# A change to a kernel

A Trainium2 kernel in raw Bass for eight cores. Each change is traced through the code before it is run; then its result is given, and at the end why.

## The inputs

From the reference program:

~~~python
D_MODEL = 1024
BATCH = 4
SEQ = 8192
DEPTH = 1
DEC_BATCH = 32
DEC_SEQ = 64
PAST_LEN = 1024
CHUNK = 64
D_POOL = D_MODEL // 2
POOL_WINDOWS = (2, 4, 8, 16)
N_POOL_GROUPS = 4
POOL_GROUP = D_POOL // N_POOL_GROUPS
POOL_STATE = 15
D_SGU = D_MODEL // 2
N_SGU_GROUPS = 4
SGU_GROUP = D_SGU // N_SGU_GROUPS
SGU_CHUNK = 128
D_IN = 2 * D_POOL + 3 * D_SGU + 2 * D_MODEL
EPS = 1e-6
kernel_name = "pool_sgu_gated_stream_encoder"
def setup_inputs(seed: int = 0) -> dict:
    key = jax.random.key(seed)
    ks = jax.random.split(key, 16)
    f32 = jnp.float32
    def nrm(k, shape, scale):
        return scale * jax.random.normal(k, shape, f32)
    return {
        "x_prompt": nrm(ks[0], (BATCH, SEQ, D_MODEL), 1.0),
        "x_sample": nrm(ks[1], (DEC_BATCH, DEC_SEQ, D_MODEL), 1.0),
        "cache_pool": nrm(ks[2], (DEPTH, DEC_BATCH, POOL_STATE, D_POOL), 1.0),
        "norm_g": 1.0 + nrm(ks[3], (DEPTH, D_MODEL), 0.05),
        "w_in": nrm(ks[4], (DEPTH, D_MODEL, D_IN), D_MODEL ** -0.5),
        "w_pool": nrm(ks[5], (DEPTH, N_POOL_GROUPS, POOL_GROUP, POOL_GROUP), POOL_GROUP ** -0.5),
        "pool_scale": 1.0 + nrm(ks[6], (DEPTH, D_POOL), 0.1),
        "ln_g": 1.0 + nrm(ks[7], (DEPTH, D_SGU), 0.05),
        "ln_b": nrm(ks[8], (DEPTH, D_SGU), 0.02),
        "w_s": nrm(ks[9], (DEPTH, N_SGU_GROUPS, SGU_CHUNK, SGU_CHUNK), SGU_CHUNK ** -0.5),
        "b_s": 1.0 + nrm(ks[10], (DEPTH, N_SGU_GROUPS, SGU_CHUNK), 0.1),
        "w_a": nrm(ks[11], (DEPTH, D_POOL, D_MODEL), D_POOL ** -0.5),
        "w_b": nrm(ks[12], (DEPTH, D_SGU, D_MODEL), D_SGU ** -0.5),
        "w_o": nrm(ks[13], (DEPTH, D_MODEL, D_MODEL), D_MODEL ** -0.5),
        "final_g": 1.0 + nrm(ks[14], (D_MODEL,), 0.05),
    }
~~~

## The kernel

This version passes the check below. Parts that the changes do not touch are left out, as marked.

~~~python
import numpy as np
from contextlib import ExitStack
import concourse.bass as bass
import concourse.mybir as mybir
from concourse.bass_utils import run_bass_kernel_spmd
F32 = mybir.dt.float32
BF16 = mybir.dt.bfloat16
ALU = mybir.AluOpType
AF = mybir.ActivationFunctionType
P = 128
D = 1024
DIN = 4608
DP = 512
TP = 512
TS = 256
H = 16
EPS = 1e-6
WINDOWS = (2, 4, 8, 16)
NPS = 8
NTMP = 10
NX = 5
C_A, C_GA, C_U, C_V, C_GB, C_RA, C_RB = 0, 512, 1024, 1536, 2048, 2560, 3584
class _Op:
    __slots__ = ("eng", "emit", "deps", "token", "is_dma", "name", "needed")
class Sched:
    ENGS = ("pe", "act", "dve", "pool", "sp")
    def __init__(self, nc, stack):
# ... lines 28 to 31 left out
        self.eng_sem = {e: stack.enter_context(nc.semaphore("prog_" + e)) for e in ("pe", "act", "dve", "pool")}
# ... lines 33 to 35 left out
    def _dma_sem(self, name):
        if name not in self.dma_sems:
            self.dma_sems[name] = self.stack.enter_context(self.nc.semaphore("dma_" + name))
            self.dma_cnt[name] = 0
        return self.dma_sems[name]
    def add(self, eng, emit, reads=(), writes=(), dma=None, name=""):
        op = _Op()
        op.eng, op.emit, op.name = eng, emit, name
        op.is_dma = dma is not None
        op.needed = False
        op.token = None
        deps = []
        for k in reads:
            w = self.last_writer.get(k)
            if w is not None:
                deps.append((w, "raw"))
        for k in writes:
            w = self.last_writer.get(k)
            if w is not None:
                deps.append((w, "waw"))
            for r in self.readers.get(k, ()):
                deps.append((r, "war"))
        for k in reads:
            self.readers.setdefault(k, []).append(op)
        for k in writes:
            self.last_writer[k] = op
            self.readers[k] = []
        final = []
        seen = set()
        for d, kind in deps:
            if d is op or id(d) in seen:
                continue
            if (not op.is_dma) and (not d.is_dma) and d.eng == eng == "pe":
                continue
            seen.add(id(d))
            final.append(d)
            d.needed = True
        op.deps = final
        if op.is_dma:
            sem = self._dma_sem(dma)
            self.dma_cnt[dma] += 16
            op.token = (sem, self.dma_cnt[dma])
        self.ops[eng].append(op)
        return op
# ... lines 80 to 101 left out
class Tile:
    def __init__(self, sample, row0, first, last_prompt):
        self.sample = sample
        self.row0 = row0
        self.first = first
        self.last_prompt = last_prompt
        self.T = TS if sample else TP
        self.ns = self.T // P
        self.n32 = []
def build_program(NT):
    nc = bass.Bass("TRN2", target_bir_lowering=False)
    def din(name, shape):
        return nc.dram_tensor(name, list(shape), F32, kind="ExternalInput").ap()
    def dout(name, shape):
        return nc.dram_tensor(name, list(shape), F32, kind="ExternalOutput").ap()
    xp_d = din("xp", [NT * TP, D])
    xh_d = din("xh", [H, D])
    xs_d = din("xs", [TS, D])
    cp_d = din("cp", [60, DP])
    cols_d = din("vecs", [P, 13])
    ident_d = din("ident", [P, P])
    ng_d = din("norm_g", [1, D])
    win_d = din("w_in", [18, P, 2048])
    wpool_d = din("w_pool", [4, P, P])
    lng_d = din("ln_g", [1, DP])
    lnb_d = din("ln_b", [1, DP])
    wst_d = din("w_s", [P, 4, P])
    bs_d = din("b_s", [1, DP])
    wa_d = din("w_a", [4, P, 1024])
    wb_d = din("w_b", [4, P, 1024])
    wo_d = din("w_o", [2, P, 4096])
    fg_d = din("final_g", [1, D])
    yp_d = dout("yp", [NT * TP, D])
    ys_d = dout("ys", [TS, D])
    spp_d = dout("spp", [15, DP])
    sps_d = dout("sps", [60, DP])
# ... lines 138 to 140 left out
    NTT = len(tiles)
    with ExitStack() as st:
        def sb(name, shape, dt):
            return st.enter_context(nc.sbuf_tensor(name, list(shape), dt))
        Win = sb("Win", [P, 18, 8, 256], BF16)
        Wa = sb("Wa", [P, 4, 4, 256], BF16)
        Wb = sb("Wb", [P, 4, 4, 256], BF16)
        Wof = sb("Wo", [P, 4096], F32)
        Wo = Wof[:, :].bitcast(BF16).rearrange("p (h k n) -> p h k n", h=2, k=8)
        Wp = sb("Wp", [P, 4, P], BF16)
        WTp = sb("WTp", [P, 4, P], BF16)
        WTs = sb("WTs", [P, 4, P], BF16)
        g_row = sb("g_row", [P, D], F32)
        fg_row = sb("fg_row", [P, D], F32)
        B2 = sb("B2", [P, 4, P], F32)
        identf = sb("identf", [P, P], F32)
        identb = sb("identb", [P, P], BF16)
        ones = sb("ones", [P, P], F32)
        cols = sb("cols", [P, 16], F32)
        row0 = sb("row0", [1, DP], F32)
        invc = sb("invc", [P, 4, H], F32)
        tmpc = sb("tmpc", [P, H], F32)
        carry = sb("carry", [P, 4, H], F32)
        tails = sb("tails", [P, 4, 64], F32)
        stats = sb("stats", [P, 256], F32)
        xr = [sb("xr%d" % i, [P, D], F32) for i in range(NX)]
        xn = [sb("xn%d" % i, [P, D], BF16) for i in range(2)]
        junk = sb("junk", [P, D], BF16)
        hTf = [sb("hT%d" % i, [P, 8 * TP], BF16) for i in range(2)]
        hTh = sb("hTh", [P, 8, H], BF16)
        tmp = [sb("tmp%d" % i, [P, H + TP], F32) for i in range(NTMP)]
        pa = [sb("pa%d" % i, [P, TP], BF16) for i in range(2)]
        fa = sb("fa", [P, 4, TP], BF16)
        n_buf = sb("n_buf", [P, 4 * DP], BF16)
        s_bf = sb("s_bf", [P, 4, TP], BF16)
        mgf = sb("mg", [P, 2048], F32)
        mg = mgf[:, :].bitcast(BF16).rearrange("p (a b) -> p a b", a=8)
        kx = {}
        ps = [st.enter_context(nc.psum_tensor("ps%d" % i, [P, 512], F32)) for i in range(NPS)]
        S = Sched(nc, st)
        v_ = lambda ap, a: ap.rearrange("p (a b) -> p a b", a=a)
        for ti, t in enumerate(tiles):
            t.b = b = ti % 2
            if t.sample:
                assert b == 1
                t.hT = v_(hTf[1][:, 0:8 * TS], 8)
# ... lines 187 to 205 left out
        kmg = [("mg", j) for j in range(8)]
        def mg_scratch(i):
            return mgf[:, i * 512:(i + 1) * 512], kmg[2 * i:2 * i + 2]
# ... lines 209 to 214 left out
        def take(kind, n):
            k = ctr[kind] % n
            ctr[kind] += 1
            return k
        def stat(n=1):
            slot = take("stat", 32)
            return stats[:, slot * 8:slot * 8 + n], ("stat", slot)
        def next_ps():
            k = take("ps", NPS)
            return ps[k], ("ps", k)
        def next_tmp():
            k = take("tmp", NTMP)
            return tmp[k], ("tmp", k)
        def dma(eng, out, in_, reads, writes, sem, name=""):
            if sem[0] in "cw":
                ctr["uniq"] += 1
                sem = "%s_%d" % (sem, ctr["uniq"])
            return S.add(eng, lambda e, o=out, i=in_: e.dma_start(out=o, in_=i), reads=reads, writes=writes,
                         dma=sem, name=name)
        out_ops = []
        def load_x_sub(t, s, after=()):
            k = take("x", NX)
            kx.setdefault(k, (xr[k], ("x", k)))
            src = (xs_d if t.sample else xp_d)[t.row0 + s * P:t.row0 + (s + 1) * P, :]
            dma("sp", xr[k][:, :], src, list(after), [("x", k)], "x%d" % k, "loadx")
            return k
        def load_block(W, src, key, i, after=()):
            sizes = W.shape[2] * W.shape[3]
            dma("pool", W[:, i, :, :].rearrange("p k n -> p (k n)"), src[i, :, 0:sizes], [],
                [(key, i)] + list(after), "w", key)
        def load_win(c0):
            load_block(Win, win_d, "Win", c0 // 256)
        def win_w(kc, c0):
            return Win[:, c0 // 256, kc, c0 % 256:c0 % 256 + P]
        def quarter(W, kc, j):
            return W[:, j // 2, kc, (j % 2) * P:(j % 2) * P + P]
        def rsqrt_chain(src, pre_scale, rd, nparts=P):
            tt, ktt = stat()
            rs, krs = stat()
            S.add("pool", lambda e: e.tensor_scalar(out=tt[0:nparts, :], in0=src, scalar1=pre_scale, scalar2=EPS,
                                                    op0=ALU.mult, op1=ALU.add), rd, [ktt])
            S.add("pool", lambda e: e.tensor_tensor(out=rs[0:nparts, :], in0=tt[0:nparts, :],
                                                    in1=neghalf[0:nparts, :], op=ALU.pow),
                  [ktt, "neghalf"], [krs])
            return rs, krs
        def prep_square(k, nparts=P):
            ss, kss = stat()
            buf, kb = kx[k]
            S.add("act", lambda e: e.activation(out=junk[0:nparts, :], in_=buf[0:nparts, :], func=AF.Square,
                                                accum_out=ss[0:nparts, :]), [kb], [kss, "junk"])
            rs, krs = rsqrt_chain(ss[0:nparts, :], 1.0 / D, [kss], nparts)
            return k, rs, krs, nparts
        def prep_scale(pk):
            k, rs, krs, nparts = pk
            buf, kb = kx[k]
            xi = take("xn", 2)
            S.add("dve", lambda e: e.scalar_tensor_tensor(
                out=xn[xi][0:nparts, :], in0=buf[0:nparts, :], scalar=rs[0:nparts, :],
                in1=g_row[0:nparts, :], op0=ALU.mult, op1=ALU.mult), [kb, krs, "g_row"], [("xn", xi)])
            return xi
        def bfview(bank):
            return bank[:, :].bitcast(BF16).rearrange("p (k t) -> p k t", k=8)
        def transpose_pe(xi, dst, kdst, n=P):
            bank, bk = next_ps()
            ptv = bfview(bank)
            def tr(e):
                ins = None
                for kc in range(8):
                    ins = e.transpose(out=ptv[:, kc, 0:n], in_=xn[xi][0:n, kc * P:(kc + 1) * P],
                                      identity=identb[0:n, 0:n])
                return ins
            S.add("pe", tr, [("xn", xi), "identb"], [bk])
            return lambda: S.add("act", lambda e: e.activation(out=dst, in_=ptv[:, :, 0:n], func=AF.Copy), [bk],
                                 [kdst])
        def transpose_dma(xi, t, s):
            extra = k_shared if tiles.index(t) == 3 else []
            S.add("sp", lambda e: e.dma_start_transpose(out=t.hT[:, :, s * P:(s + 1) * P], in_=xn[xi][:, :]),
                  reads=[("xn", xi)], writes=[t.khT[s]] + [k for k in extra if k != t.khT[s]],
                  dma="tr%d%d" % (t.b, s), name="xpose")
        def group(cols_n, mms, rk):
            bank, bk = next_ps()
            n = len(mms)
            def mm(e):
                ins = None
                for i, (l, r) in enumerate(mms):
                    ins = e.matmul(out=bank[:, 0:cols_n], lhsT=l, rhs=r, start=(i == 0), stop=(i == n - 1))
                return ins
            S.add("pe", mm, rk, [bk])
            return bank, bk
        def win_group(t, c0):
            return group(t.T, [(win_w(kc, c0), t.hT[:, kc, :]) for kc in range(8)],
                         [("Win", c0 // 256)] + t.khT)
        def v_mm(t, s):
            return group(512, [(t.hT[:, kc, s * P:(s + 1) * P], Win[:, C_V // 256:C_V // 256 + 2, kc, :])
                               for kc in range(8)],
                         [("Win", C_V // 256), ("Win", C_V // 256 + 1), t.khT[s]])
        def v_half(t, s, h, bank, bk):
            i = C_V // 256 + h
            def mm(e):
                ins = None
                for kc in range(8):
                    ins = e.matmul(out=bank[:, h * 256:(h + 1) * 256], lhsT=t.hT[:, kc, s * P:(s + 1) * P],
                                   rhs=Win[:, i, kc, :], start=(kc == 0), stop=(kc == 7))
                return ins
            S.add("pe", mm, [("Win", i), t.khT[s]], [bk])
        def v_norm(t, s, bank, bk):
            st6, k6 = stat(6)
            mv, kmv = stat(2)
            nmr, knm = stat()
            S.add("dve", lambda e: e.bn_stats(out=st6, in_=bank[:, :]), [bk], [k6])
            S.add("dve", lambda e: e.bn_aggr(out=mv, in_=st6), [k6], [kmv])
            rstd, krs = rsqrt_chain(mv[:, 1:2], 1.0, [kmv])
            S.add("pool", lambda e: e.tensor_scalar(out=nmr, in0=mv[:, 0:1], scalar1=rstd, scalar2=-1.0,
                                                    op0=ALU.mult, op1=ALU.mult), [kmv, krs], [knm])
            S.add("act", lambda e: e.activation(out=t.n[:, s, :], in_=bank[:, :], func=AF.Identity,
                                                scale=rstd, bias=nmr), [bk, krs, knm], [t.kn[s]])
            if t.sample:
                n32, kn32 = Wof[:, s * DP:(s + 1) * DP], ("wo_n", s)
                S.add("act", lambda e: e.activation(out=n32, in_=bank[:, :], func=AF.Identity,
                                                    scale=rstd, bias=nmr), [bk, krs, knm, "wo_x"], [kn32])
                t.n32.append((s, n32, kn32))
        lnr = Wof[:, 2048:3072]
        def v_rows_out(t):
            for s, n32, kn32 in t.n32:
                S.add("pool", lambda e, n32=n32: e.tensor_tensor(out=n32, in0=n32, in1=lnr[:, 0:DP],
                                                                 op=ALU.mult), [kn32, "wo_g"], [kn32])
                S.add("pool", lambda e, n32=n32: e.tensor_tensor(out=n32, in0=n32, in1=lnr[:, DP:2 * DP],
                                                                 op=ALU.add), [kn32, "wo_b"], [kn32])
                out_ops.append(dma("sp", sv_d[s * P:(s + 1) * P, :], n32, [kn32], [], "sv%d" % s))
        def tv(buf, lo, hi, sample):
            if sample:
                return buf[:, 0:320].rearrange("p (s l) -> p s l", s=4)[:, :, lo:hi]
            return buf[:, lo:hi]
        def a_group(t, g):
            sl, ksl = next_tmp()
            L = 80 if t.sample else H + TP
# ... lines 351 to 365 left out
            for i in range(g + 1):
# ... lines 367 to 369 left out
                S.add("dve", lambda e, dst=dst, src=src, lo=lo, k=k: e.tensor_tensor(
                    out=tv(dst, lo, L, t.sample), in0=tv(src, lo, L, t.sample), in1=tv(src, lo - k, L - k, t.sample),
                    op=ALU.add), [ksrc], [kdst])
                src, ksrc = dst, kdst
            pi = take("pa", 2)
            pav = pa[pi][:, 0:t.T]
            outv = pav.rearrange("p (s l) -> p s l", s=4) if t.sample else pav
            S.add("dve", lambda e: e.scalar_tensor_tensor(
                out=outv, in0=tv(src, H, L, t.sample), scalar=1.0 / w, in1=tv(sl, H, L, t.sample),
                op0=ALU.mult, op1=ALU.subtract), [ksrc, ksl], [("pa", pi)])
            if t.first:
                S.add("dve", lambda e: e.tensor_tensor(out=tmpc[:, :], in0=src[:, H:2 * H], in1=invc[:, g, :],
                                                       op=ALU.mult), [ksrc, "invc"], ["tmpc"])
                S.add("dve", lambda e: e.tensor_tensor(out=pav[:, 0:H], in0=tmpc[:, :], in1=sl[:, H:2 * H],
                                                       op=ALU.subtract), ["tmpc", ksl], [("pa", pi)])
            if t.sample:
                S.add("dve", lambda e: e.tensor_copy(out=tg, in_=tv(sl, L - H, L, True)), [ksl], [("tails", g)])
            else:
                S.add("dve", lambda e: e.tensor_copy(out=carry[:, g, :], in_=sl[:, TP:TP + H]), [ksl],
                      [("carry", g)])
            return g, pi, sg, ksg
        def a_finish(t, ag):
            g, pi, sg, ksg = ag
            bank, bk = group(t.T, [(Wp[:, g, :], pa[pi][:, 0:t.T])], ["Wp", ("pa", pi)])
            S.add("dve", lambda e: e.scalar_tensor_tensor(
                out=t.fa[:, g, :], in0=bank[:, 0:t.T], scalar=psc_col(g), in1=sg[:, 0:t.T],
                op0=ALU.mult, op1=ALU.mult), [bk, "cols", ksg], [t.kfa[g]])
        def gb_group(t, g):
            bank, bk = win_group(t, C_GB + g * P)
            sg, ksg = next_tmp()
            S.add("act", lambda e: e.activation(out=sg[:, 0:t.T], in_=bank[:, 0:t.T], func=AF.Silu), [bk], [ksg])
            bank2, bk2 = win_group(t, C_U + g * P)
            S.add("dve", lambda e: e.tensor_tensor(out=sg[:, 0:t.T], in0=bank2[:, 0:t.T], in1=sg[:, 0:t.T],
                                                   op=ALU.mult), [bk2, ksg], [ksg])
            return g, sg, ksg
        def z_group(t, gg):
            g, sg, ksg = gg
            bank, bk = next_ps()
            WT = WTs if t.sample else WTp
            def mm(e):
                ins = None
                for s in range(t.ns):
                    ins = e.matmul(out=bank[:, s * P:(s + 1) * P], lhsT=t.n[:, s, g * P:(g + 1) * P],
                                   rhs=WT[:, g, :], start=True, stop=True)
                return ins
            S.add("pe", mm, ["WTs" if t.sample else "WTp"] + t.kn, [bk])
            z, kz = next_tmp()
            if t.sample:
                zv = z[:, 0:TS].rearrange("p (s i) -> p s i", s=4)
                bv = bank[:, 0:TS].rearrange("p (s i) -> p s i", s=4)
                b2 = B2[:, g:g + 1, 0:64].broadcast_to([P, 4, 64])
            else:
                zv = z[:, 0:TP].rearrange("p (s i) -> p s i", s=4)
                bv = bank[:, :].rearrange("p (s i) -> p s i", s=4)
                b2 = B2[:, g:g + 1, :].broadcast_to([P, 4, P])
            S.add("dve", lambda e: e.scalar_tensor_tensor(out=zv, in0=bv, scalar=lng_col(g), in1=b2,
                                                          op0=ALU.mult, op1=ALU.add),
                  [bk, "cols", "B2"], [kz])
            S.add("dve", lambda e: e.tensor_tensor(out=t.s[:, g, :], in0=z[:, 0:t.T], in1=sg[:, 0:t.T],
                                                   op=ALU.mult), [kz, ksg], [t.ks[g]])
        def merge_block(t, j, mid=()):
            T = t.T
            ba, ka = win_group(t, C_RA + j * P)
            sa, ksa = next_tmp()
            S.add("act", lambda e: e.activation(out=sa[:, 0:T], in_=ba[:, 0:T], func=AF.Sigmoid), [ka], [ksa])
            bb, kb = win_group(t, C_RB + j * P)
            sbt, ksb = next_tmp()
            S.add("act", lambda e: e.activation(out=sbt[:, 0:T], in_=bb[:, 0:T], func=AF.Sigmoid), [kb], [ksb])
            for x in mid:
                a_finish(*x)
            ya, kya = group(T, [(quarter(Wa, kc, j), t.fa[:, kc, :]) for kc in range(4)],
                            [("Wa", j // 2)] + t.kfa)
            S.add("dve", lambda e: e.tensor_tensor(out=sa[:, 0:T], in0=ya[:, 0:T], in1=sa[:, 0:T], op=ALU.mult),
                  [kya, ksa], [ksa])
            yb, kyb = group(T, [(quarter(Wb, kc, j), t.s[:, kc, :]) for kc in range(4)],
                            [("Wb", j // 2)] + t.ks)
            S.add("dve", lambda e: e.tensor_tensor(out=sbt[:, 0:T], in0=yb[:, 0:T], in1=sbt[:, 0:T], op=ALU.mult),
                  [kyb, ksb], [ksb])
            S.add("dve", lambda e: e.tensor_tensor(out=t.mg[:, j, :], in0=sa[:, 0:T], in1=sbt[:, 0:T], op=ALU.add),
                  [ksa, ksb], [t.kmg[j]])
# ... lines 450 to 471 left out
        def out_finish(t, o):
# ... lines 473 to 477 left out
            out_ops.append(dma("sp", dst, xr[xk][:, :], [("x", xk)], [], "y%d" % xk, "store"))
        def stage_O(t, xks, last, then=None):
            pend = None
            for s in range(t.ns):
# ... lines 482 to 487 left out
            out_finish(t, pend)
        def state_rows(src, kread, n, outs):
            bank, bk = next_ps()
            def tr(e):
                ins = None
                for g in range(4):
                    ins = e.transpose(out=bank[0:n, g * P:(g + 1) * P], in_=src[:, g, :], identity=identf[:, :])
                return ins
            S.add("pe", tr, kread + ["identf"], [bk])
            sl, ksl = next_tmp()
            S.add("act", lambda e: e.activation(out=sl[0:n, 0:512], in_=bank[0:n, :], func=AF.Copy), [bk], [ksl])
            for i, (r0, dst) in enumerate(outs):
                out_ops.append(dma("sp", dst, sl[r0:r0 + 15, 0:512], [ksl], [], "st%d_%d" % (n, i), "state"))
        cpt = Wof[0:64, 3072:3584]
        def load_tails():
            S.add("dve", lambda e: e.memset(cpt, 0.0), [], ["wo_c"])
            for sg in range(4):
                dma("sp", cpt[sg * H + 1:(sg + 1) * H, :], cp_d[sg * 15:(sg + 1) * 15, :], ["wo_c"],
                    [("cpt", sg)], "c", "cp")
        def spread_tails():
            bank, bk = next_ps()
            def tr(e):
                ins = None
                for g in range(4):
                    ins = e.transpose(out=bank[:, g * 64:(g + 1) * 64], in_=cpt[:, g * P:(g + 1) * P],
                                      identity=identf[0:64, 0:64])
                return ins
            S.add("pe", tr, ["wo_c", "identf"] + [("cpt", sg) for sg in range(4)], [bk])
            S.add("act", lambda e: e.activation(out=tails[:, :, :], in_=bank[:, 0:256].rearrange(
                "p (g l) -> p g l", g=4), func=AF.Copy), [bk], [("tails", g) for g in range(4)])
        WT32, kW32 = mg_scratch(0)
        WS32, kS32 = mg_scratch(1)
        v4 = lambda ap: ap.rearrange("p (g i) -> p g i", g=4)
        WT32v, WS32v = v4(WT32), v4(WS32)
        def load_spatial(eng):
            dma(eng, WT32v[0:64, :, :], wst_d[0:64, :, :], kW32, ["WT0"], "c")
            dma(eng, WT32v[64:128, :, 64:128], wst_d[64:128, :, 64:128], kW32, ["WT1"], "c")
        def load_spatial_s(eng):
            dma(eng, WS32v[0:64, :, 0:64], wst_d[0:64, :, 0:64], kS32, ["WS0"], "c")
            dma(eng, WS32v[64:128, :, 64:128], wst_d[0:64, :, 0:64], kS32, ["WS1"], "c")
        def spread_bs():
            bank, bk = next_ps()
            S.add("pe", lambda e: e.matmul(out=bank[:, :], lhsT=ones[0:1, :], rhs=row0[0:1, :],
                                           start=True, stop=True), ["row0", "ones"], [bk])
            S.add("dve", lambda e: e.tensor_copy(out=B2.rearrange("p g i -> p (g i)"), in_=bank[:, :]), [bk], ["B2"])
        def setup_spatial():
            S.add("act", lambda e: e.activation(out=WTp.rearrange("p g i -> p (g i)"), in_=WT32, func=AF.Copy),
                  kW32 + ["WT0", "WT1"], ["WTp"])
            S.add("act", lambda e: e.activation(out=WTs.rearrange("p g i -> p (g i)"), in_=WS32, func=AF.Copy),
                  kS32 + ["WS0", "WS1"], ["WTs"])
            bank2, bk2 = next_ps()
            S.add("pe", lambda e: e.matmul(out=bank2[:, :], lhsT=ones[:, :], rhs=WT32, start=True, stop=True),
                  kW32 + ["WT0", "WT1", "ones"], [bk2])
            for g in range(4):
                S.add("dve", lambda e, g=g: e.scalar_tensor_tensor(
                    out=B2[:, g, :], in0=bank2[:, g * P:(g + 1) * P], scalar=lnb_col(g), in1=B2[:, g, :],
                    op0=ALU.mult, op1=ALU.add), [bk2, "cols", "B2"], ["B2"])
        def invc_steps():
            S.add("dve", lambda e: e.memset(invc[:, :, :], 0.0), [], ["invc"])
            for g, w in enumerate(WINDOWS):
                for i in range(w - 1):
                    S.add("dve", lambda e, g=g, i=i, w=w: e.memset(invc[:, g, i:i + 1], 1.0 / (i + 1) - 1.0 / w),
                          [], ["invc"])
        def make_invc():
            for g, w in enumerate(WINDOWS):
                S.add("dve", lambda e, g=g, w=w: e.tensor_scalar(
                    out=invc[:, g, :], in0=invc[:, g, :], scalar1=first_col, scalar2=1.0 / w,
                    op0=ALU.mult, op1=ALU.add), ["cols"], ["invc"])
        t0, t1 = tiles[0], tiles[1]
        dma("act", g_row[:, :], ng_d.partition_broadcast(P), [], ["g_row"], "c")
        x0 = [load_x_sub(t0, 0)]
        load_win(C_V)
        load_win(C_V + 256)
        dma("act", identf[:, :], ident_d[:, :], [], ["identf"], "c")
        dma("act", row0[:, :], bs_d[:, :], [], ["row0"], "c")
        dma("act", cols[:, 0:13], cols_d[:, :], [], ["cols"], "c")
        S.add("dve", lambda e: e.memset(ones[:, :], 1.0), [], ["ones"])
        S.add("dve", lambda e: e.memset(neghalf, -0.5), [], ["neghalf"])
        warm, kwarm = stat()
        S.add("act", lambda e: e.activation(out=warm, in_=ones[:, 0:1], func=AF.Square), ["ones"], [kwarm])
        S.add("dve", lambda e: e.memset(WT32v[64:128, :, 0:64], 0.0), [], kW32)
        S.add("dve", lambda e: e.memset(WS32, 0.0), [], kS32)
        load_spatial("act")
        x0 += [load_x_sub(t0, s) for s in range(1, 4)]
        xsk = [load_x_sub(t1, 0)]
        kx["s1"] = (Wof[:, 0:1024], "wo_x")
        kx["h"] = (Wof[:, 1024:2048], "wo_h")
        dma("sp", kx["h"][0][0:H, :], xh_d[:, :], [], ["wo_h"], "c", "loadxh")
        dma("sp", kx["s1"][0], xs_d[P:2 * P, :], [], ["wo_x"], "c", "loadx")
        load_spatial_s("sp")
        load_tails()
        dma("sp", lnr[:, 0:DP], lng_d.partition_broadcast(P), [], ["wo_g"], "c")
        dma("sp", lnr[:, DP:2 * DP], lnb_d.partition_broadcast(P), [], ["wo_b"], "c")
        order = [C_GB, C_U, C_GB + 256, C_U + 256, C_A, C_GA, "Wp", C_A + 256, C_GA + 256]
        for i in range(4):
            order += [C_RA + i * 256, C_RB + i * 256, ("Wa", i), ("Wb", i)]
        kwo = [["wo_x", "wo_h", ("wo_n", 0), ("wo_n", 1)], ["wo_g", "wo_b", "wo_c"] + [("cpt", i) for i in range(4)]]
        def load_weights(n):
            for _ in range(min(n, len(order))):
                w = order.pop(0)
                if w == "Wp":
                    dma("pool", Wp[:, :, :], wpool_d.rearrange("g c d -> c g d"), [], ["Wp"], "w", "wp")
                elif isinstance(w, int):
                    load_win(w)
                else:
                    load_block({"Wa": Wa, "Wb": Wb}[w[0]], {"Wa": wa_d, "Wb": wb_d}[w[0]], *w)
        invc_steps()
        make_invc()
        S.add("dve", lambda e: e.tensor_copy(out=identb[:, :], in_=identf[:, :]), ["identf"], ["identb"])
        spread_bs()
        subs = [(t0, s) for s in range(4)] + [(t1, s) for s in range(2)]
        xk = x0 + xsk + ["s1"]
        vb = {}
        def start_scale(i):
            pk = prep_square(xk[i])
            load_weights(1)
            return prep_scale(pk)
        def start_xpose(i, xi):
            t, s = subs[i]
            return transpose_pe(xi, t.hT[:, :, s * P:(s + 1) * P], t.khT[s])
        def start_v(i, h=None):
            if i not in vb:
                vb[i] = next_ps()
            for hh in range(2) if h is None else (h,):
                v_half(*subs[i], hh, *vb[i])
        def start_norm(i):
            v_norm(*subs[i], *vb[i])
        c = start_xpose(0, start_scale(0))
        xi = start_scale(1)
        c()
        start_v(0, 0)
        c = start_xpose(1, xi)
        xi = start_scale(2)
        c()
        start_v(1, 0)
        c = start_xpose(2, xi)
        xi = start_scale(3)
        c()
        start_v(2, 0)
        for i in range(3):
            start_v(i, 1)
        c = start_xpose(3, xi)
        xi = start_scale(4)
        c()
        start_norm(0)
        start_v(3)
        c = start_xpose(4, xi)
        xih = prep_scale(prep_square("h", H))
        xi = start_scale(5)
        c()
        start_norm(1)
        load_weights(1)
        ch = transpose_pe(xih, hTh[:, :, :], "hTh", H)
        start_v(4)
        c = start_xpose(5, xi)
        ch()
        c()
        start_norm(2)
        load_weights(1)
        start_v(5)
        start_norm(3)
        load_weights(1)
        setup_spatial()
        spread_tails()
        start_norm(4)
        start_norm(5)
        load_weights(len(order))
        v_rows_out(t1)
        for h in range(2):
            load_block(Wo, wo_d, "Wo", h, kwo[h])
        def carry_in(g):
            bankh, bkh = group(H, [(win_w(kc, C_A + g * P), hTh[:, kc, :]) for kc in range(8)],
                               [("Win", g // 2), "hTh"])
            S.add("act", lambda e: e.activation(out=carry[:, g, :], in_=bankh[:, 0:H], func=AF.Copy), [bkh],
                  [("carry", g)])
        def stage_A(ts):
            pend = []
            for g in range(4):
                for t in ts:
                    if t.first:
                        carry_in(g)
                    if len(pend) == 2:
                        a_finish(*pend.pop(0))
                    ag = a_group(t, g)
                    if len(ts) == 1 and pend:
                        a_finish(*pend.pop(0))
                    pend.append((t, ag))
            return pend
        def stage_B(ts, pend):
            gbs = []
            for g in range(4):
                for t in ts:
                    gg = gb_group(t, g)
                    if pend:
                        a_finish(*pend.pop(0))
                    if len(gbs) == len(ts):
                        z_group(*gbs.pop(0))
                    gbs.append((t, gg))
            for x in gbs:
                z_group(*x)
        def stage_M(t, nxt, nx, mid=()):
            pks = []
            def scale_next():
                if pks:
                    s, pk = pks.pop(0)
                    transpose_dma(prep_scale(pk), nxt, s)
            for j in range(8):
                merge_block(t, j, mid if j == 0 else ())
                scale_next()
                if nx is not None and j < nxt.ns:
                    pks.append((j, prep_square(nx[j])))
            while pks:
                scale_next()
        def load_next(t, after=()):
            return [load_x_sub(t, s, after) for s in range(t.ns)]
        stage_B([t0, t1], [])
        pend = stage_A([t0, t1])
        state_rows(tails, [("tails", g) for g in range(4)], 64,
                   [(sg * H + 1, sps_d[sg * 15:(sg + 1) * 15, :]) for sg in range(4)])
        nx = load_next(tiles[2], [("Wb", 3)])
        dma("sp", fg_row[:, :], fg_d.partition_broadcast(P), [], ["fg_row"], "c")
        stage_M(t0, None, None, pend)
        stage_M(t1, tiles[2], nx)
        res0 = load_next(t0)
        res1 = [load_x_sub(t1, 0)]
        stage_O(t0, res0, False, lambda: res1.append(load_x_sub(t1, 1)))
        stage_O(t1, res1, False)
        prev = None
        for ti in range(2, NTT):
            t = tiles[ti]
            nxt = tiles[ti + 1] if ti + 1 < NTT else None
            for s in range(t.ns):
                v_norm(t, s, *v_mm(t, s))
            if prev is not None:
                stage_O(prev[0], prev[1], False)
            pend = stage_A([t])
# ... lines 724 to 738 left out
            def _(eng):
                S.emit_engine("sp", eng)
            @block.tensor
            def _(eng):
                S.emit_engine("pe", eng)
            @block.scalar
            def _(eng):
                S.emit_engine("act", eng)
            @block.vector
            def _(eng):
                S.emit_engine("dve", eng)
            @block.gpsimd
            def _(eng):
                S.emit_engine("pool", eng)
    return nc
_PROG_CACHE = {}
def kernel(x_prompt, x_sample, cache_pool, norm_g, w_in, w_pool, pool_scale, ln_g, ln_b, w_s, b_s,
# ... lines 756 to 758 left out
    B, SEQ, _ = x_prompt.shape
    DB, DS, _ = x_sample.shape
    n_cores = 8
    assert B * 2 == n_cores and DB == 4 * n_cores and DS == 64
    half = SEQ // 2
    NT = half // TP
    assert NT * TP == half
    if NT not in _PROG_CACHE:
        _PROG_CACHE[NT] = build_program(NT)
    nc = _PROG_CACHE[NT]
    def blocks(w, kc, nb, width):
        w = f(w).reshape(kc, P, nb, width)
        return np.ascontiguousarray(w.transpose(2, 1, 0, 3)).reshape(nb, P, kc * width)
    shared = {
        "ident": np.eye(P, dtype=np.float32),
        "norm_g": f(norm_g).reshape(1, D),
        "w_in": blocks(w_in, 8, 18, 256),
        "w_pool": f(w_pool).reshape(4, P, P),
        "ln_g": f(ln_g).reshape(1, DP),
        "ln_b": f(ln_b).reshape(1, DP),
        "w_s": np.ascontiguousarray(f(w_s).reshape(4, P, P).transpose(2, 0, 1)),
        "b_s": f(b_s).reshape(1, DP),
        "w_a": blocks(w_a, 4, 4, 256),
        "w_b": blocks(w_b, 4, 4, 256),
# ... lines 783 to 785 left out
    vec_cols = np.concatenate([f(v).reshape(4, P).T for v in (ln_g, ln_b, pool_scale)], axis=1)
    in_maps = []
    for c in range(n_cores):
        sq, hf = c // 2, c % 2
        m = dict(shared)
        m["xp"] = np.ascontiguousarray(x_prompt[sq, hf * half:(hf + 1) * half, :])
        if hf == 0:
            m["xh"] = np.zeros((H, D), np.float32)
        else:
            m["xh"] = np.ascontiguousarray(x_prompt[sq, half - H:half, :])
        m["xs"] = np.ascontiguousarray(x_sample[4 * c:4 * c + 4].reshape(TS, D))
        m["cp"] = np.ascontiguousarray(cache_pool[0, 4 * c:4 * c + 4].reshape(60, DP))
        first = np.full((P, 1), 1.0 if hf == 0 else 0.0, np.float32)
        m["vecs"] = np.ascontiguousarray(np.concatenate([vec_cols, first], axis=1))
        in_maps.append(m)
    res = run_bass_kernel_spmd(nc, in_maps, core_ids=list(range(n_cores)))
    outs = res.results
    y_prompt = np.empty((B, SEQ, D), np.float32)
    y_sample = np.empty((DB, DS, D), np.float32)
    st_pp = np.empty((1, B, 15, DP), np.float32)
    st_ps = np.empty((1, DB, 15, DP), np.float32)
    st_v = np.empty((1, DB, DS, DP), np.float32)
    for c in range(n_cores):
        sq, hf = c // 2, c % 2
# ... lines 810 to 818 left out
~~~

## The check

Each version is built for the chip and then run in the instruction-level simulator with its race detector on. The run must end, and the outputs must be finite and agree with the reference within bounds. A version can fail by a data race, a semaphore race, a deadlock, NaN or inf, wrong values, a read of memory that it has not written, or a refusal by the build. The simulator fills memory that was never written with NaN and refuses most reads of bytes that still belong to an earlier tile. The race detector takes semaphore waits and drains, with what follows from them, as order. Queue order serves between TensorE's matmuls and transposes, except in the row-tile case below; on another engine it does not order a compute instruction's write after an earlier compute instruction's read, whatever the distance. It also counts as data races, when nothing orders them, two engines on one PSUM bank and 32-partition quadrant, reads included; two matmuls from different row tiles of one tiling mode into one bank and quadrant; and two Pool instructions in which different Q7 cores both read or both write the same 16 partitions, the cores being counted from each operand's start partition. A wait on an engine's compute instruction covers its earlier compute instructions. Most reads of SBUF or PSUM bytes last written under another tensor's name are refused, padding included.

## Change 1, to the kernel above

~~~diff
--- before.py
+++ after.py
@@ -118,8 +118,7 @@
     xh_d = din("xh", [H, D])
     xs_d = din("xs", [TS, D])
     cp_d = din("cp", [60, DP])
-    cols_d = din("vecs", [P, 13])
-    ident_d = din("ident", [P, P])
+    pack_d = din("pack", [P, P + 13])
     ng_d = din("norm_g", [1, D])
     win_d = din("w_in", [18, P, 2048])
     wpool_d = din("w_pool", [4, P, P])
@@ -153,11 +152,12 @@
         g_row = sb("g_row", [P, D], F32)
         fg_row = sb("fg_row", [P, D], F32)
         B2 = sb("B2", [P, 4, P], F32)
-        identf = sb("identf", [P, P], F32)
+        pack = sb("packs", [P, P + 16], F32)
+        identf = pack[:, 0:P]
         identb = sb("identb", [P, P], BF16)
         ones = sb("ones", [P, P], F32)
-        cols = sb("cols", [P, 16], F32)
-        row0 = sb("row0", [1, DP], F32)
+        cols = pack[:, P:P + 16]
+        ibase = sb("ibase", [P, H], F32)
         invc = sb("invc", [P, 4, H], F32)
         tmpc = sb("tmpc", [P, H], F32)
         carry = sb("carry", [P, 4, H], F32)
@@ -177,6 +177,8 @@
         mg = mgf[:, :].bitcast(BF16).rearrange("p (a b) -> p a b", a=8)
         kx = {}
         ps = [st.enter_context(nc.psum_tensor("ps%d" % i, [P, 512], F32)) for i in range(NPS)]
+        row0 = Wof[0:1, 3584:4096]
+        grow = mgf[0:1, 1024:2048]
         S = Sched(nc, st)
         v_ = lambda ap, a: ap.rearrange("p (a b) -> p a b", a=a)
         for ti, t in enumerate(tiles):
@@ -270,7 +272,7 @@
             xi = take("xn", 2)
             S.add("dve", lambda e: e.scalar_tensor_tensor(
                 out=xn[xi][0:nparts, :], in0=buf[0:nparts, :], scalar=rs[0:nparts, :],
-                in1=g_row[0:nparts, :], op0=ALU.mult, op1=ALU.mult), [kb, krs, "g_row"], [("xn", xi)])
+                in1=g_row[0:nparts, :], op0=ALU.mult, op1=ALU.mult), [kb, krs, ("g_row", 0), ("g_row", 1)], [("xn", xi)])
             return xi
         def bfview(bank):
             return bank[:, :].bitcast(BF16).rearrange("p (k t) -> p k t", k=8)
@@ -317,7 +319,7 @@
                                    rhs=Win[:, i, kc, :], start=(kc == 0), stop=(kc == 7))
                 return ins
             S.add("pe", mm, [("Win", i), t.khT[s]], [bk])
-        def v_norm(t, s, bank, bk):
+        def v_norm(t, s, bank, bk, dve=False):
             st6, k6 = stat(6)
             mv, kmv = stat(2)
             nmr, knm = stat()
@@ -326,8 +328,12 @@
             rstd, krs = rsqrt_chain(mv[:, 1:2], 1.0, [kmv])
             S.add("pool", lambda e: e.tensor_scalar(out=nmr, in0=mv[:, 0:1], scalar1=rstd, scalar2=-1.0,
                                                     op0=ALU.mult, op1=ALU.mult), [kmv, krs], [knm])
-            S.add("act", lambda e: e.activation(out=t.n[:, s, :], in_=bank[:, :], func=AF.Identity,
-                                                scale=rstd, bias=nmr), [bk, krs, knm], [t.kn[s]])
+            if dve:
+                S.add("dve", lambda e: e.tensor_scalar(out=t.n[:, s, :], in0=bank[:, :], scalar1=rstd, scalar2=nmr,
+                                                       op0=ALU.mult, op1=ALU.add), [bk, krs, knm], [t.kn[s]])
+            else:
+                S.add("act", lambda e: e.activation(out=t.n[:, s, :], in_=bank[:, :], func=AF.Identity,
+                                                    scale=rstd, bias=nmr), [bk, krs, knm], [t.kn[s]])
             if t.sample:
                 n32, kn32 = Wof[:, s * DP:(s + 1) * DP], ("wo_n", s)
                 S.add("act", lambda e: e.activation(out=n32, in_=bank[:, :], func=AF.Identity,
@@ -379,7 +385,7 @@
                 op0=ALU.mult, op1=ALU.subtract), [ksrc, ksl], [("pa", pi)])
             if t.first:
                 S.add("dve", lambda e: e.tensor_tensor(out=tmpc[:, :], in0=src[:, H:2 * H], in1=invc[:, g, :],
-                                                       op=ALU.mult), [ksrc, "invc"], ["tmpc"])
+                                                       op=ALU.mult), [ksrc, ("invc", g)], ["tmpc"])
                 S.add("dve", lambda e: e.tensor_tensor(out=pav[:, 0:H], in0=tmpc[:, :], in1=sl[:, H:2 * H],
                                                        op=ALU.subtract), ["tmpc", ksl], [("pa", pi)])
             if t.sample:
@@ -394,14 +400,20 @@
             S.add("dve", lambda e: e.scalar_tensor_tensor(
                 out=t.fa[:, g, :], in0=bank[:, 0:t.T], scalar=psc_col(g), in1=sg[:, 0:t.T],
                 op0=ALU.mult, op1=ALU.mult), [bk, "cols", ksg], [t.kfa[g]])
-        def gb_group(t, g):
-            bank, bk = win_group(t, C_GB + g * P)
+        def gb_mm(t, g):
+            return win_group(t, C_GB + g * P)
+        def gb_act(t, bank, bk):
             sg, ksg = next_tmp()
             S.add("act", lambda e: e.activation(out=sg[:, 0:t.T], in_=bank[:, 0:t.T], func=AF.Silu), [bk], [ksg])
+            return sg, ksg
+        def gb_u(t, g, sg, ksg):
             bank2, bk2 = win_group(t, C_U + g * P)
             S.add("dve", lambda e: e.tensor_tensor(out=sg[:, 0:t.T], in0=bank2[:, 0:t.T], in1=sg[:, 0:t.T],
                                                    op=ALU.mult), [bk2, ksg], [ksg])
             return g, sg, ksg
+        def gb_group(t, g, early):
+            sg = early[(t, g)] if (t, g) in early else gb_act(t, *gb_mm(t, g))
+            return gb_u(t, g, *sg)
         def z_group(t, gg):
             g, sg, ksg = gg
             bank, bk = next_ps()
@@ -527,7 +539,7 @@
             dma(eng, WS32v[64:128, :, 64:128], wst_d[0:64, :, 0:64], kS32, ["WS1"], "c")
         def spread_bs():
             bank, bk = next_ps()
-            S.add("pe", lambda e: e.matmul(out=bank[:, :], lhsT=ones[0:1, :], rhs=row0[0:1, :],
+            S.add("pe", lambda e: e.matmul(out=bank[:, :], lhsT=ones[0:1, :], rhs=row0,
                                            start=True, stop=True), ["row0", "ones"], [bk])
             S.add("dve", lambda e: e.tensor_copy(out=B2.rearrange("p g i -> p (g i)"), in_=bank[:, :]), [bk], ["B2"])
         def setup_spatial():
@@ -542,46 +554,51 @@
                 S.add("dve", lambda e, g=g: e.scalar_tensor_tensor(
                     out=B2[:, g, :], in0=bank2[:, g * P:(g + 1) * P], scalar=lnb_col(g), in1=B2[:, g, :],
                     op0=ALU.mult, op1=ALU.add), [bk2, "cols", "B2"], ["B2"])
-        def invc_steps():
-            S.add("dve", lambda e: e.memset(invc[:, :, :], 0.0), [], ["invc"])
-            for g, w in enumerate(WINDOWS):
-                for i in range(w - 1):
-                    S.add("dve", lambda e, g=g, i=i, w=w: e.memset(invc[:, g, i:i + 1], 1.0 / (i + 1) - 1.0 / w),
-                          [], ["invc"])
+        def invc_base():
+            for i in range(H):
+                S.add("dve", lambda e, i=i: e.memset(ibase[:, i:i + 1], 1.0 / (i + 1)), [], [("ib", i)])
         def make_invc():
             for g, w in enumerate(WINDOWS):
                 S.add("dve", lambda e, g=g, w=w: e.tensor_scalar(
+                    out=invc[:, g, :], in0=ibase[:, :], scalar1=-1.0 / w, scalar2=0.0, op0=ALU.add, op1=ALU.max),
+                    [("ib", i) for i in range(H)], [("invc", g)])
+            for g, w in enumerate(WINDOWS):
+                S.add("dve", lambda e, g=g, w=w: e.tensor_scalar(
                     out=invc[:, g, :], in0=invc[:, g, :], scalar1=first_col, scalar2=1.0 / w,
-                    op0=ALU.mult, op1=ALU.add), ["cols"], ["invc"])
+                    op0=ALU.mult, op1=ALU.add), ["cols", ("invc", g)], [("invc", g)])
         t0, t1 = tiles[0], tiles[1]
-        dma("act", g_row[:, :], ng_d.partition_broadcast(P), [], ["g_row"], "c")
+        dma("act", grow, ng_d[:, :], [], ["grow"] + kmg[4:8], "c")
         x0 = [load_x_sub(t0, 0)]
         load_win(C_V)
         load_win(C_V + 256)
-        dma("act", identf[:, :], ident_d[:, :], [], ["identf"], "c")
-        dma("act", row0[:, :], bs_d[:, :], [], ["row0"], "c")
-        dma("act", cols[:, 0:13], cols_d[:, :], [], ["cols"], "c")
+        dma("act", pack[:, 0:P + 13], pack_d[:, :], [], ["identf", "cols"], "c")
         S.add("dve", lambda e: e.memset(ones[:, :], 1.0), [], ["ones"])
         S.add("dve", lambda e: e.memset(neghalf, -0.5), [], ["neghalf"])
         warm, kwarm = stat()
         S.add("act", lambda e: e.activation(out=warm, in_=ones[:, 0:1], func=AF.Square), ["ones"], [kwarm])
+        for _ in range(4):
+            bankw, bkw = next_ps()
+            S.add("pe", lambda e, bankw=bankw: e.matmul(out=bankw[:, 0:P], lhsT=ones[:, :], rhs=ones[:, :], start=True,
+                                                        stop=True), ["ones"], [bkw])
+        invc_base()
         S.add("dve", lambda e: e.memset(WT32v[64:128, :, 0:64], 0.0), [], kW32)
         S.add("dve", lambda e: e.memset(WS32, 0.0), [], kS32)
-        load_spatial("act")
         x0 += [load_x_sub(t0, s) for s in range(1, 4)]
         xsk = [load_x_sub(t1, 0)]
         kx["s1"] = (Wof[:, 0:1024], "wo_x")
         kx["h"] = (Wof[:, 1024:2048], "wo_h")
+        dma("sp", kx["s1"][0], xs_d[P:2 * P, :], [], ["wo_x"], "c", "loadx")
+        dma("sp", row0, bs_d[:, :], [], ["row0"], "c")
+        load_spatial("sp")
+        load_spatial_s("sp")
         dma("sp", kx["h"][0][0:H, :], xh_d[:, :], [], ["wo_h"], "c", "loadxh")
-        dma("sp", kx["s1"][0], xs_d[P:2 * P, :], [], ["wo_x"], "c", "loadx")
-        load_spatial_s("sp")
         load_tails()
         dma("sp", lnr[:, 0:DP], lng_d.partition_broadcast(P), [], ["wo_g"], "c")
         dma("sp", lnr[:, DP:2 * DP], lnb_d.partition_broadcast(P), [], ["wo_b"], "c")
         order = [C_GB, C_U, C_GB + 256, C_U + 256, C_A, C_GA, "Wp", C_A + 256, C_GA + 256]
         for i in range(4):
             order += [C_RA + i * 256, C_RB + i * 256, ("Wa", i), ("Wb", i)]
-        kwo = [["wo_x", "wo_h", ("wo_n", 0), ("wo_n", 1)], ["wo_g", "wo_b", "wo_c"] + [("cpt", i) for i in range(4)]]
+        kwo = [["wo_x", "wo_h", ("wo_n", 0), ("wo_n", 1)], ["wo_g", "wo_b", "wo_c", "row0"] + [("cpt", i) for i in range(4)]]
         def load_weights(n):
             for _ in range(min(n, len(order))):
                 w = order.pop(0)
@@ -591,17 +608,21 @@
                     load_win(w)
                 else:
                     load_block({"Wa": Wa, "Wb": Wb}[w[0]], {"Wa": wa_d, "Wb": wb_d}[w[0]], *w)
-        invc_steps()
-        make_invc()
-        S.add("dve", lambda e: e.tensor_copy(out=identb[:, :], in_=identf[:, :]), ["identf"], ["identb"])
-        spread_bs()
+        for h in range(2):
+            bankg, bkg = next_ps()
+            S.add("pe", lambda e, h=h, bankg=bankg: e.matmul(out=bankg[:, :], lhsT=ones[0:1, :],
+                                                             rhs=grow[:, h * 512:(h + 1) * 512],
+                                                             start=True, stop=True), ["grow", "ones"] + kmg[4:8],
+                  [bkg])
+            S.add("dve", lambda e, h=h, bankg=bankg: e.tensor_copy(out=g_row[:, h * 512:(h + 1) * 512],
+                                                                   in_=bankg[:, :]), [bkg], [("g_row", h)])
         subs = [(t0, s) for s in range(4)] + [(t1, s) for s in range(2)]
         xk = x0 + xsk + ["s1"]
         vb = {}
-        def start_scale(i):
+        def start_square(i):
             pk = prep_square(xk[i])
             load_weights(1)
-            return prep_scale(pk)
+            return pk
         def start_xpose(i, xi):
             t, s = subs[i]
             return transpose_pe(xi, t.hT[:, :, s * P:(s + 1) * P], t.khT[s])
@@ -611,46 +632,46 @@
             for hh in range(2) if h is None else (h,):
                 v_half(*subs[i], hh, *vb[i])
         def start_norm(i):
-            v_norm(*subs[i], *vb[i])
-        c = start_xpose(0, start_scale(0))
-        xi = start_scale(1)
-        c()
-        start_v(0, 0)
-        c = start_xpose(1, xi)
-        xi = start_scale(2)
-        c()
-        start_v(1, 0)
-        c = start_xpose(2, xi)
-        xi = start_scale(3)
-        c()
-        start_v(2, 0)
+            v_norm(*subs[i], *vb[i], True)
+        early = {}
+        pk = start_square(0)
+        S.add("act", lambda e: e.activation(out=identb[:, :], in_=identf, func=AF.Copy), ["identf"], ["identb"])
+        c = start_xpose(0, prep_scale(pk))
+        for i in range(1, 4):
+            xi = prep_scale(start_square(i))
+            c()
+            c = start_xpose(i, xi)
+            start_v(i - 1, 0)
         for i in range(3):
             start_v(i, 1)
-        c = start_xpose(3, xi)
-        xi = start_scale(4)
+        xi = prep_scale(start_square(4))
         c()
         start_norm(0)
+        c = start_xpose(4, xi)
         start_v(3)
-        c = start_xpose(4, xi)
-        xih = prep_scale(prep_square("h", H))
-        xi = start_scale(5)
+        xi = prep_scale(start_square(5))
         c()
         start_norm(1)
+        c = start_xpose(5, xi)
+        eb0 = gb_mm(t0, 0)
+        start_norm(2)
+        c()
+        start_v(4)
+        eb1 = gb_mm(t0, 1)
+        start_norm(3)
+        start_v(5)
         load_weights(1)
-        ch = transpose_pe(xih, hTh[:, :, :], "hTh", H)
-        start_v(4)
-        c = start_xpose(5, xi)
+        ch = transpose_pe(prep_scale(prep_square("h", H)), hTh[:, :, :], "hTh", H)
         ch()
-        c()
-        start_norm(2)
-        load_weights(1)
-        start_v(5)
-        start_norm(3)
-        load_weights(1)
+        early[(t0, 0)] = gb_act(t0, *eb0)
+        early[(t0, 1)] = gb_act(t0, *eb1)
+        start_norm(4)
+        start_norm(5)
+        load_weights(2)
+        spread_bs()
         setup_spatial()
         spread_tails()
-        start_norm(4)
-        start_norm(5)
+        make_invc()
         load_weights(len(order))
         v_rows_out(t1)
         for h in range(2):
@@ -673,11 +694,11 @@
                         a_finish(*pend.pop(0))
                     pend.append((t, ag))
             return pend
-        def stage_B(ts, pend):
+        def stage_B(ts, pend, early=()):
             gbs = []
             for g in range(4):
                 for t in ts:
-                    gg = gb_group(t, g)
+                    gg = gb_group(t, g, early)
                     if pend:
                         a_finish(*pend.pop(0))
                     if len(gbs) == len(ts):
@@ -685,7 +706,7 @@
                     gbs.append((t, gg))
             for x in gbs:
                 z_group(*x)
-        def stage_M(t, nxt, nx, mid=()):
+        def stage_M(t, nxt, nx, mid=(), at2=None):
             pks = []
             def scale_next():
                 if pks:
@@ -694,19 +715,21 @@
             for j in range(8):
                 merge_block(t, j, mid if j == 0 else ())
                 scale_next()
+                if j == 2 and at2 is not None:
+                    at2()
                 if nx is not None and j < nxt.ns:
                     pks.append((j, prep_square(nx[j])))
             while pks:
                 scale_next()
         def load_next(t, after=()):
             return [load_x_sub(t, s, after) for s in range(t.ns)]
-        stage_B([t0, t1], [])
+        stage_B([t0, t1], [], early)
         pend = stage_A([t0, t1])
-        state_rows(tails, [("tails", g) for g in range(4)], 64,
-                   [(sg * H + 1, sps_d[sg * 15:(sg + 1) * 15, :]) for sg in range(4)])
         nx = load_next(tiles[2], [("Wb", 3)])
         dma("sp", fg_row[:, :], fg_d.partition_broadcast(P), [], ["fg_row"], "c")
-        stage_M(t0, None, None, pend)
+        stage_M(t0, None, None, pend, lambda: state_rows(
+            tails, [("tails", g) for g in range(4)], 64,
+            [(sg * H + 1, sps_d[sg * 15:(sg + 1) * 15, :]) for sg in range(4)]))
         stage_M(t1, tiles[2], nx)
         res0 = load_next(t0)
         res1 = [load_x_sub(t1, 0)]
@@ -770,7 +793,6 @@
         w = f(w).reshape(kc, P, nb, width)
         return np.ascontiguousarray(w.transpose(2, 1, 0, 3)).reshape(nb, P, kc * width)
     shared = {
-        "ident": np.eye(P, dtype=np.float32),
         "norm_g": f(norm_g).reshape(1, D),
         "w_in": blocks(w_in, 8, 18, 256),
         "w_pool": f(w_pool).reshape(4, P, P),
@@ -796,7 +818,7 @@
         m["xs"] = np.ascontiguousarray(x_sample[4 * c:4 * c + 4].reshape(TS, D))
         m["cp"] = np.ascontiguousarray(cache_pool[0, 4 * c:4 * c + 4].reshape(60, DP))
         first = np.full((P, 1), 1.0 if hf == 0 else 0.0, np.float32)
-        m["vecs"] = np.ascontiguousarray(np.concatenate([vec_cols, first], axis=1))
+        m["pack"] = np.ascontiguousarray(np.concatenate([np.eye(P, dtype=np.float32), vec_cols, first], axis=1))
         in_maps.append(m)
     res = run_bass_kernel_spmd(nc, in_maps, core_ids=list(range(n_cores)))
     outs = res.results
~~~

### Trace

1. Hunks in order.
- `pack_d` [128,141] replaces `cols_d` and `ident_d`.
- `pack` [128,144] holds `identf` (0:128) and `cols` (128:144); `ibase` is new; the `row0` tensor goes.
- `row0 = Wof[0:1, 3584:4096]`, `grow = mgf[0:1, 1024:2048]`.
- `prep_scale` reads `("g_row", 0/1)`.
- `v_norm` gains a DVE `tensor_scalar` path from PSUM.
- `a_group` reads `("invc", g)`.
- `gb_group` splits into `gb_mm`, `gb_act`, `gb_u`.
- `spread_bs` takes the `row0` view.
- `invc` is built from `ibase`.
- Prologue: `grow` and `pack` DMAs, four warm matmuls, SP loads reordered, "row0" added to `kwo[1]`.
- `g_row` is built by two matmuls and two copies.
- New start sequence with early banks `eb0`, `eb1`; `spread_bs` and `make_invc` move later.
- `stage_B` takes `early`; `state_rows` moves into `stage_M` after j == 2.
- The host builds `pack`.

2. PSUM ring, `take("ps", 8)`, from a count of 0; the counter's setup is left out, and a different start only rotates the numbers. Warm matmuls take 0 to 3, `bankg` 4 and 5, xpose0 6. Loop: xpose1 7, vb0 0, xpose2 1, vb1 2, xpose3 3, vb2 4. Then xpose4 5, vb3 6, xpose5 7, eb0 0, vb4 1, eb1 2, vb5 3, the h transpose 4, `spread_bs` 5, `setup_spatial` 6, `spread_tails` 7.

3. Is any bank retaken before its readers are added? `S.add` draws a WAR edge only to readers already registered.
- eb0 on bank 0 follows `start_norm(0)`; vb4 on bank 1 follows the copy of xpose2 (`c()` at i = 3).
- eb1 on bank 2 follows `start_norm(1)`; vb5 on bank 3 follows the `c()` after `start_square(4)`.
- The h transpose on bank 4 follows `start_norm(2)`; vb3 on bank 6 follows xpose0's copy.
- Bank 5: xpose4's copy comes before `spread_bs`. Bank 6: `start_norm(3)` comes before `setup_spatial`. Bank 7: xpose1's copy precedes xpose5, whose `c()` precedes `spread_tails`.
- `stage_B` starts on banks 0, 1, 2, 3, after both `gb_act` calls and `start_norm(4)`, `start_norm(5)`.
Every reuse has its reader registered first.

4. Do two engines meet on one bank in `v_norm`? The Trainium skill, "PSUM — Partial Sum Buffer", says ScalarE and VectorE reads of one bank and quadrant collide, reads against reads included. Before the change the sample branch ran: DVE `bn_stats` reads the bank, `bn_aggr`, Pool chain to `krs` and `knm`, then two ACT reads, both waiting on `knm`, which follows `bn_stats`. One engine read the bank at a time.

5. After the change `start_norm` passes `True`. For subs 4 and 5, tile t1: `xsk = [load_x_sub(t1, 0)]` with `xs_d` rows for "s1", `v_rows_out(t1)` and `assert b == 1` mark t1 as the sample tile. For `start_norm(4)` on bank 1:
- DVE: `tensor_scalar(out=t.n[:, s, :], in0=bank[:, :], ...)`, reads `[bk, krs, knm]`, writes `t.kn[0]`.
- ACT: `activation(out=n32, in_=bank[:, :], ...)`, reads `[bk, krs, knm, "wo_x"]`, writes `("wo_n", 0)`.
Both only read `bk`, and `add` makes no edge between readers. The ACT op depends on the PE writer of bank 1, the Pool ops for `krs` and `knm`, and the `wo_x` DMA; `("wo_n", 0)` has no earlier writer.

6. Could an earlier ACT wait cover the DVE op? The ACT queue before it holds the h copy and the two `gb_act` Silu ops, all added before the DVE `tensor_scalar`, so their dependencies lie earlier. The Pool `nmr` op follows `bn_aggr`, which sits before the `tensor_scalar` on DVE. In the other direction, the DVE op is added first and waits on no later ACT op. Both are released by the same `knm` increment and read all 128 partitions of bank 1: an unordered pair on one bank and quadrant. `start_norm(5)` repeats it on bank 3. The wait emission in `emit_engine` and `finalize` is left out; the printed dependencies hold no edge.

7. Subs 0 to 3 belong to t0, not sample: only DVE reads those banks in `v_norm`. The operand set is one PSUM tensor input and two fp32 pointer scalars from `stats`, which is legal.

8. `grow`: fp32 columns 1024:2048 of `mgf` are `mg_scratch(2)` and `(3)`, keys `kmg[4:8]`; `WT32` and `WS32` use 0:1024 with `kmg[0:4]`, so they are disjoint. The DMA writes "grow" before the matmuls read it, and later writers of `kmg[4:8]` get a WAR edge on those matmuls. Which keys `t.kmg` holds is left out. A one-partition `ones[0:1, :]` matmul against 512 columns fills one bank with `start=True`, and each DVE copy waits on `bkg`.

9. Row tiles: the `bankg` matmuls have K = 1 and use banks 4 and 5; the next PE writes there (vb2, xpose4) wait on the DVE copies through the WAR edge. `spread_bs` on bank 5 waits on the ACT copy of xpose4. Each such pair is ordered by a semaphore.

10. `row0` at `Wof` 3584:4096 lies past `cpt` (3072:3584) and inside `Wo` half 1 (2048:4096). With "row0" in `kwo[1]` the half-1 load waits on the `spread_bs` matmul, which is added earlier.

11. `invc`: max(1/(i+1) − 1/w, 0) equals the old value for i < w − 1 and is 0 from i = w − 1 on; for w = 4, i = 2 gives 1/3 − 1/4, i = 3 gives 0. The second loop reads `("invc", g)` and "cols", and `a_group` comes later. `cols` columns 0:13 come from the `pack` DMA at 128:141. The writer of `neghalf` is the DVE memset under its own key.

12. `tmp` ring of 10: `gb_act` takes 0 and 1. `stage_B` g = 0 takes 2 for t1; at g = 1, t0 uses slot 1 and z(t0,0) takes 3, freeing slot 0's last use. Then (t1,1) 4, z 5, (t0,2) 6, z(t0,1) 7 ends slot 1, (t1,2) 8, z 9, (t0,3) 0. Both early slots are consumed before the wrap. The `xn` pair alternates with each transpose added before the slot's next `prep_scale`.

13. Weights: `eb0` and `eb1` need `("Win", 8)`, `C_GB`, first in `order`, loaded at `start_square(0)`. `state_rows` moved later still reads `("tails", g)` after `stage_A`, and takes a `tmp` slot after `merge_block` has finished with `mid`.

14. Weighing. Space change is small, the new operands are legal, and no dependency points forward, so neither a refusal nor a deadlock is expected. The one fault is step 6: DVE and ACT read bank 1, then bank 3, with no order, on every core and every schedule, in the prologue before any output. The forecast is a PSUM bank conflict reported as a data race.

Verdict before the run: it fails with a data race (chance of passing: 5 in 100).

### Result

The version failed with a data race.

~~~text
PsumBankConflict: PSUM bank conflict (core 0): DVE READ(ps1) and the earlier Activation READ(ps1) both use PSUM bank 1, partitions 0-31, and nothing orders them: the earlier instruction is Activation instruction #21 and engine DVE is only synchronized with Activation instructions through #17.
Prior Instruction I-5386 : ACT Activation out=[dt.float32@Wo_set:[[4096, 128], [1, 512]]] in=[dt.float32@ps1_set:[[512, 128], [1, 512]], dt.float32@stats_set+96:[[256, 128], [1, 1]], dt.float32@stats_set+112:[[256, 128], [1, 1]], 0] func=ActivationFunctionType.Identity  update:S[prog_act]++1
Current Instruction I-6461 : DVE TensorScalarPtr out=[dt.bfloat16@junk_set:[[1024, 128], [1, 512]]] in=[dt.float32@ps1_set:[[512, 128], [1, 512]], dt.float32@stats_set+112:[[256, 128], [1, 1]], dt.float32@stats_set+96:[[256, 128], [1, 1]]] op0=AluOpType.mult reverse0=False op1=AluOpType.add reverse1=False apply_transpose=False is_tensor_scalar_addr=False is_scalar_tensor_tensor=False is_tensor_tensor_scan=False negate_second_output=False  update:S[prog_dve]++1
~~~

## Trying a fix

Step 6 found this fault. The message's ps1 is its bank 1: Activation #21 is the n32 activation of start_norm(4), writing Wo_set, and the DVE instruction is tensor_scalar, writing junk_set. Reading t.kn[s] in the n32 activation supplies the missing edge, for bank 3 too.

~~~diff
--- before.py
+++ after.py
@@ -338,5 +338,5 @@
                 n32, kn32 = Wof[:, s * DP:(s + 1) * DP], ("wo_n", s)
                 S.add("act", lambda e: e.activation(out=n32, in_=bank[:, :], func=AF.Identity,
-                                                    scale=rstd, bias=nmr), [bk, krs, knm, "wo_x"], [kn32])
+                                                    scale=rstd, bias=nmr), [bk, krs, knm, "wo_x", t.kn[s]], [kn32])
                 t.n32.append((s, n32, kn32))
         lnr = Wof[:, 2048:3072]
~~~

The DVE tensor_scalar writes t.kn[s] just before, so the n32 activation now waits for it on banks 1 and 3, and the normalisation stays on DVE. The edge points backward, so it closes no cycle. No bank, slot or byte count changes. The remaining risk is a second fault after the prologue, or in the left-out keys of t1.n, which the message places in junk; the printed chains show none. Chance of passing: 87 in 100.

The patched version passed the check.

The run confirms that the added read of `t.kn[s]` removes the reported conflict and that nothing else in the patched version fails the check; it was not run on a chip. The patch cures the fault with a true order and keeps the DVE path. The two reads of a sample bank can no longer overlap. Adding the DVE op after the ACT read and giving it `kn32` among its reads would also order them; moving it alone would not, since `add` makes no edge between two readers. The forecast's remark on t1.n rests on left-out keys.

## Why change 1 failed

The deciding rule is in the Trainium skill, "PSUM — Partial Sum Buffer": two engines may not use one bank and quadrant without an order, even when both only read.

In the passing kernel both of these reads ran on ACT, behind `knm` and therefore behind DVE's `bn_stats`, so one engine used the bank at a time.

On a chip (not run), overlapping reads would, by that page, raise a collision error and mostly return wrong data.

The trace in hindsight. Steps 5 and 6 decided it and hold. The bank count of step 2 recounts to bank 1 for `vb[4]`.

The message settles step 6's doubt about `emit_engine` and `finalize`: no left-out wait orders the pair. The repeat on bank 3 was not reported, since the check stopped at bank 1; the patched version orders it with the same line.

Steps 2 and 12 assumed left-out counter starts, step 5 inferred that `t1` is the sample tile, and steps 8 and 11 rested on left-out definitions of `t.kmg` and `neghalf`. No step noted that the sample `t.n` lies in `junk`, as I-6461 shows; the patched version's pass brought no fault there.

To carry over. When one of two reads of a PSUM bank moves to another engine under a scheduler that orders only RAW, WAW and WAR, list every reader of that bank, conditional branches included, and check that an edge, or a chain of edges, orders readers on different engines that touch the same quadrant.
